# A change to a kernel

A Trainium2 kernel in Tile. Each change is traced through the code before it is run; then its result is given, and at the end why.

## The inputs

From the reference program:

~~~python
D_MODEL = 1024
BATCH = 1
SEQ = 1024
DEPTH = 2
CTX_LEN = 256
GRID_W = 64
Q_BLOCK = 128
ROPE_THETA = 10000.0
NORM_EPS = 1e-6
N_MIXERS = 2
GQA_HEADS = 16
GQA_KV_HEADS = 4
GQA_GROUP = GQA_HEADS // GQA_KV_HEADS
GQA_HEAD_DIM = 64
GQA_WIDTH = GQA_HEADS * GQA_HEAD_DIM
GQA_KV_WIDTH = GQA_KV_HEADS * GQA_HEAD_DIM
GQA_IN_COLS = 2 * GQA_KV_WIDTH + 2 * GQA_WIDTH
GQA_CTX_COLS = 2 * GQA_KV_WIDTH
MLA_HEADS = 16
MLA_NOPE = 64
MLA_ROPE = 32
MLA_V = 64
MLA_Q_LORA = 384
MLA_KV_LORA = 256
MLA_WIDTH = MLA_HEADS * MLA_V
MLA_CTX_COLS = MLA_KV_LORA + MLA_ROPE
MLA_IN_COLS = MLA_CTX_COLS + MLA_Q_LORA + MLA_WIDTH
kernel_name = "hybrid_gqa_mla_diffusion_block"
_drawn_inputs = setup_inputs
def setup_inputs(seed: int = 0) -> dict:
    key = jax.random.key(seed)
    ks = jax.random.split(key, 24)
    D = D_MODEL
    return {
        "x": _normal(ks[0], (BATCH, SEQ, D), 1.0),
        "c": _normal(ks[1], (BATCH, D), 1.0),
        "ctx": _normal(ks[2], (BATCH, CTX_LEN, D), 1.0),
        "c_ctx": _normal(ks[3], (D,), 1.0),
        "l0_w_mod": _normal(ks[4], (D, 3 * D), 0.5 * D ** -0.5),
        "l0_b_mod": _normal(ks[5], (3 * D,), 0.01),
        "l0_norm": _gain(ks[6], D),
        "l0_w_in": _normal(ks[7], (D, GQA_IN_COLS), D ** -0.5),
        "l0_q_norm": _gain(ks[8], GQA_HEAD_DIM),
        "l0_k_norm": _gain(ks[9], GQA_HEAD_DIM),
        "l0_w_out": _normal(ks[10], (GQA_WIDTH, D), GQA_WIDTH ** -0.5),
        "l1_w_mod": _normal(ks[11], (D, 3 * D), 0.5 * D ** -0.5),
        "l1_b_mod": _normal(ks[12], (3 * D,), 0.01),
        "l1_norm": _gain(ks[13], D),
        "l1_w_in": _normal(ks[14], (D, MLA_IN_COLS), D ** -0.5),
        "l1_kv_a_norm": _gain(ks[15], MLA_KV_LORA),
        "l1_w_kv_b": _normal(ks[16], (MLA_KV_LORA, MLA_HEADS * (MLA_NOPE + MLA_V)), MLA_KV_LORA ** -0.5),
        "l1_q_a_norm": _gain(ks[17], MLA_Q_LORA),
        "l1_w_q_b": _normal(ks[18], (MLA_Q_LORA, MLA_HEADS * (MLA_NOPE + MLA_ROPE)), MLA_Q_LORA ** -0.5),
        "l1_q_norm": _gain(ks[19], MLA_NOPE + MLA_ROPE),
        "l1_k_nope_norm": _gain(ks[20], MLA_NOPE),
        "l1_k_rope_norm": _gain(ks[21], MLA_ROPE),
        "l1_w_out": _normal(ks[22], (MLA_WIDTH, D), MLA_WIDTH ** -0.5),
    }
def setup_inputs(seed=0):
    import zlib
    import numpy as np
    out = dict(_drawn_inputs(seed))
    spreads = {}
    factors = {'ctx': 8.0,
     'c_ctx': 3.369,
     'l0_b_mod': 8.0,
     'l0_norm': 8.0,
     'l0_q_norm': 8.0,
     'l0_k_norm': 8.0,
     'l1_b_mod': 8.0,
     'l1_norm': 8.0,
     'l1_kv_a_norm': 8.0,
     'l1_q_a_norm': 8.0,
     'l1_w_q_b': 4.025,
     'l1_q_norm': 8.0,
     'l1_k_nope_norm': 8.0,
     'l1_k_rope_norm': 21.726}
    for name, (base, spread) in spreads.items():
        noise = np.random.default_rng([zlib.crc32(name.encode()), seed]).standard_normal(out[name].shape)
        drawn = base * np.exp(spread * noise) if base else spread * noise
        out[name] = __import__('jax').numpy.asarray(drawn.astype(out[name].dtype))
    for name, factor in factors.items():
        out[name] = (out[name] * factor).astype(out[name].dtype)
    return out
~~~

## The kernel

This version passes the check below. Parts that the changes do not touch are left out, as marked.

~~~python
from contextlib import ExitStack
import numpy as np
import concourse.bass as bass
import concourse.tile as tile
from concourse import mybir
from concourse.masks import make_identity
from concourse._compat import with_exitstack
F32 = mybir.dt.float32
F32R = mybir.dt.float32r
BF16 = mybir.dt.bfloat16
AF = mybir.ActivationFunctionType
ALU = mybir.AluOpType
AX = mybir.AxisListType
PSUM = bass.MemoryType.PSUM
DRAM = bass.MemoryType.DRAM
P = 128
D = 1024
KT = D // P
NL = 1024
NC = 256
NT = NL + NC
TL = NL // P
TT = NT // P
EPS = 1e-6
def raw(ap):
    return ap.bitcast(F32)
@with_exitstack
def hybrid_kernel(ctx: ExitStack, tc: tile.TileContext, ins: dict, out: bass.AP):
    nc = tc.nc
    pe, act, dve, pool, sp = nc.tensor, nc.scalar, nc.vector, nc.gpsimd, nc.sync
    x_in = ins["x"][0]
    ctx_in = ins["ctx"][0]
    const = ctx.enter_context(tc.tile_pool(name="const", bufs=1))
    dram = ctx.enter_context(tc.tile_pool(name="dram", bufs=1, space=DRAM))
    ring = ctx.enter_context(tc.tile_pool(name="ring", bufs=2))
    rawp = ctx.enter_context(tc.tile_pool(name="raw", bufs=3))
    sm_pool = ctx.enter_context(tc.tile_pool(name="sm", bufs=3))
    ident = const.tile([P, P], F32, name="ident")
# ... lines 39 to 45 stand in the diff
    q0h = dram.tile([8, P, NT], F32, name="q0h")
    q0l = dram.tile([8, P, NT], F32, name="q0l")
    k0h = dram.tile([2, P, NT], F32, name="k0h")
    k0l = dram.tile([2, P, NT], F32, name="k0l")
    q1h = dram.tile([16, 96, NL], F32, name="q1h")
    q1l = dram.tile([16, 96, NL], F32, name="q1l")
# ... lines 52 to 56 left out
    vd = [dram.tile([n, TT, P, 256], F32, name=f"vd{n}") for n in (1, 4)]
# ... lines 58 to 61 left out
    def split(hi, lo, src):
        act.copy(hi, src)
        dve.tensor_sub(lo, src, raw(hi))
    def mm3(ps, lh, ll, rh, rl, ks, first=True, last=True, between=None):
        ks = list(ks)
        for i, k in enumerate(ks):
# ... lines 68 to 72 left out
    def staged(items, *stages):
        items = list(items)
        held = {}
# ... lines 76 to 80 left out
    def later(item, held):
        return held
# ... lines 83 to 90 left out
        a = ring.tile([P, 4096], dtype, name="wa", tag="wa")
# ... lines 92 to 94 left out
    def sub_any(lo, a, b, share):
        lo_turn[0] += 1
        eng = dve if share and lo_turn[0] % share == 0 else pool
        eng.tensor_sub(lo, a, b)
    def load_weight(w, kt, c0, cols, share=2, slot=None, todo=None):
        a, b = slot or ring_pair()
        wh = a[:, : kt * cols].rearrange("p (k n) -> p k n", n=cols)
        wl = b[:, : kt * cols].rearrange("p (k n) -> p k n", n=cols)
        src = w[:, c0:c0 + cols].rearrange("(k p) n -> p k n", p=P)
        wid = min(cols, 1024)
        step = max(1, 1024 // cols)
        for k in range(0, kt, step):
            for c in range(0, cols, wid):
                n = min(step, kt - k)
                def piece(k=k, n=n, c=c):
                    r = rawp.tile([P, 1024], F32, name="wraw", tag="wraw")
                    rv = r[:, : n * wid].rearrange("p (k n) -> p k n", n=wid)
                    ks, cs = slice(k, k + n), slice(c, c + wid)
                    sp.dma_start(rv, src[:, ks, cs])
                    for j in range(n):
                        act.copy(wh[:, k + j, cs], rv[:, j, :])
                        sub_any(wl[:, k + j, cs], rv[:, j, :], raw(wh[:, k + j, cs]), share)
                if todo is None:
                    piece()
# ... lines 119 to 126 stand in the diff
    def cond_setup(sb, ps):
# ... lines 128 to 144 stand in the diff
            sp.dma_start(rows[32 * l:32 * l + 24, :], ins[f"l{l}_b_mod"].rearrange("(a p) -> a p", p=P))
            sp.dma_start(rows[32 * l + 24:32 * l + 32, :], ins[f"l{l}_norm"].rearrange("(a p) -> a p", p=P))
# ... lines 147 to 153 stand in the diff
            st = {}
            w = ins[f"l{l}_w_mod"]
# ... lines 156 to 178 stand in the diff
                    brow = rowp.tile([P, 512], F32, name="modbrow", tag="w512")[:2, :]
                    for r in range(2):
                        sp.dma_start(brow[r:r + 1, :],
                                     ins[f"l{l}_b_mod"][2 * D + cs.start:2 * D + cs.stop].rearrange("(o n) -> o n", o=1))
                    pg = ps_tp.tile([P, 512], F32, name="tp", tag="tp")[:2, :]
                    pe.matmul(pg, lhsT=fold, rhs=st["row"], start=True, stop=True)
                    dve.tensor_add(brow, pg, brow)
                    sp.dma_start(gated[l][:, cs], brow)
                    return
                t = ps_tp.tile([P, 512], F32, name="tp", tag="tp")
                for k in range(KT // 2):
                    pe.matmul(t[:, 2 * k:2 * k + 2], lhsT=st["row"][:, k * P:(k + 1) * P], rhs=fold, start=True, stop=True)
                tv = t[:, :KT].rearrange("p (k j) -> p k j", j=2)
                k0 = 4 * half
                ks = slice(k0, k0 + 4)
                bias = colsT[:, l, 8 * sec + k0:8 * sec + k0 + 4].unsqueeze(2).broadcast_to([P, 4, 2])
                if sec == 0:
                    dve.tensor_tensor(Bv[l][:, ks, :], tv, bias, op=ALU.add)
                else:
                    nw = colsT[:, l, 24 + k0:24 + k0 + 4].unsqueeze(2).broadcast_to([P, 4, 2])
                    s1 = const.tile([P, 4, 2], F32, name="mods1", tag="mods1")
                    dve.tensor_tensor(s1, tv, bias, op=ALU.add)
                    dve.scalar_tensor_tensor(A[l][:, ks, :], s1, 1.0, nw, op0=ALU.add, op1=ALU.mult)
            last = at_step - 1 + lag
# ... lines 203 to 208 left out
    def drain(gen):
# ... lines 210 to 217 left out
    def modulate(l, pair, xs, hT, ps_tp, tmpp, share=2, k2s=range(KT // 2)):
        cond = 1 if pair == 4 else 0
        hh, hl = hT[cond]
        cs = slice(0, 256) if cond else slice(pair * 256, pair * 256 + 256)
        for k2 in k2s:
# ... lines 223 to 233 left out
            hi = hh[:, 2 * k2:2 * k2 + 2, cs]
            act.copy(hi, hv)
            sub_any(hl[:, 2 * k2:2 * k2 + 2, cs], hv, raw(hi), share)
    def h_cols(hT, tt):
        hh, hl = hT[0 if tt < TL else 1]
        cs = slice((tt % TL) * P, (tt % TL + 1) * P)
        return (lambda k: hh[:, k, cs]), (lambda k: hl[:, k, cs])
    def alloc_hT(stl, stc, l):
        lat = stl.enter_context(tc.tile_pool(name=f"hlat{l}", bufs=1, reuse_waits="tile"))
        cxt = stc.enter_context(tc.tile_pool(name=f"hctx{l}", bufs=1, reuse_waits="tile"))
        return ((lat.tile([P, KT, NL], F32R, name="hh"), lat.tile([P, KT, NL], F32R, name="hl")),
                (cxt.tile([P, KT, NC], F32R, name="hhc"), cxt.tile([P, KT, NC], F32R, name="hlc")))
    def gate_slice(l, c, m, s0, n, w, hT, ps_mm, wk):
        hh, hl = hT[0 if s0 < NL else 1]
        hs = slice(s0 % NL, s0 % NL + n)
        ms = slice(m * P, (m + 1) * P)
        ps = ps_mm.tile([P, 512], F32, name="mm", tag="mm")
        mm3(ps[:, :n], lambda k: w[0][:, k, ms], lambda k: w[1][:, k, ms],
            lambda k: hh[:, k, hs], lambda k: hl[:, k, hs], range(KT))
        th = wk.tile([P, 512], F32, name="gth", tag="w512")
        act.activation(th[:, :n], ps[:, :n], AF.Tanh, scale=0.5)
        dve.scalar_tensor_tensor(th[:, :n], th[:, :n], 1.0, ps[:, :n], op0=ALU.add, op1=ALU.mult)
        sp.dma_start(sgd[l][4 * c + m, :, s0:s0 + n], th[:, :n])
    class Attention:
        def __init__(self, l, units, ops):
            self.l, self.units, self.ops = l, units, ops
            self.state = {}
            self.vcache = {}
            self.kcache = {}
            self.sm = sm_pool
            self.step = 0
            self.deferred = []
# ... lines 266 to 271 stand in the diff
            self.qp = st.enter_context(tc.tile_pool(name=f"qp{l}", bufs=self.ops["qbufs"], side="right", reuse_waits="tile"))
            self.ps_m = st.enter_context(tc.tile_pool(name=f"psm{l}", bufs=1, space=PSUM, side="right", reuse_waits="tile"))
        def open_late(self, st, stp):
# ... lines 275 to 291 stand in the diff
            kind, i = step
            m = self.ps_m.tile([P, 1024], F32, name="mx", tag="mx")
            if kind == "lat":
                for n in range(2):
                    pe.matmul(m[:, n * 512:(n + 1) * 512], lhsT=s["mq"][:, i * P:(i + 1) * P],
                              rhs=s["mk"][:, n * 512:(n + 1) * 512], start=True, stop=True)
                dve.reduce_max(s["mA"][:, i:i + 1], m, axis=AX.X)
            else:
# ... lines 300 to 302 left out
                              rhs=s["mk"][:, NL:NT], start=True, stop=True)
                dve.reduce_max(s["mB"][:, 4 * i:4 * i + 4], m.rearrange("p (a b) -> p a b", a=4), axis=AX.X)
        def do_shift(self, u):
            s = self.state[id(u)]
            c = s["mB"]
            if u["kind"] == "lat":
# ... lines 309 to 320 stand in the diff
            if u["kind"] == "lat":
                s["mA"] = self.sm.tile([P, 8], F32, name="mA", tag="mA")
            s["mB"] = self.sm.tile([P, 8], F32, name="mB", tag="mB")
            self.state[id(u)] = s
            if u["kind"] == "lat":
                self.todo += [(u, ("lat", i)) for i in range(8)]
            self.todo += [(u, ("ctx", 0)), (u, ("ctx", 1))]
            self.started += 1
        def maxima(self, upto, limit):
            while self.done < upto:
                if not self.todo:
                    if self.started >= min(limit, len(self.units)):
                        break
                    self.start_unit()
                u, m = self.todo.pop(0)
                self.done += 1
                self.do_max(u, m)
                if m == ("ctx", 1):
                    self.do_shift(u)
        def do_scores(self, u, kt):
            s = self.state[id(u)]
            ps = self.ps_s.tile([P, 1024], F32, name="st", tag="st")
            prods = self.ops["scores"](s, kt)
            for j, (lh, rf) in enumerate(prods):
                for n in range(2):
                    pe.matmul(ps[:, n * 512:(n + 1) * 512], lhsT=lh, rhs=rf(n),
                              start=(j == 0), stop=(j == len(prods) - 1))
            p = self.pp.tile([P, 1024], F32, name="p", tag="p")
            act.activation(p, ps, AF.Exp, scale=self.ops["scale"])
            self.add_up(u, kt, p)
            return p
        def add_up(self, u, kt, p):
# ... lines 353 to 372 stand in the diff
            if group[0][0] == kts[0]:
                s["av"] = self.ps_o.tile([P, 512], F32, name="av", tag="av")
                s["v"] = self.load_v(u)
            for kt, p in group:
                for n in range(2):
                    pe.matmul(s["av"][64 * n:64 * n + 64, :], lhsT=s["v"][:, kt, u["vc"]:u["vc"] + 64],
# ... lines 379 to 384 stand in the diff
        def run_deferred(self, upto):
            due = sorted((d for d in self.deferred if d[0] <= upto), key=lambda d: d[0])
            self.deferred = [d for d in self.deferred if d[0] > upto]
            for d in due:
                d[1]()
        def finish(self, u):
            l, op, sm = self.l, self.op, self.sm
            s = self.state.pop(id(u))
# ... lines 393 to 399 stand in the diff
                if lat:
                    r = slice(64 * u["par"], 64 * u["par"] + 64)
                    return [(slice(64 * n, 64 * n + 64), dst[u["pair"], r, 512 * n:512 * n + 512], lambda t: t)
                            for n in range(2)]
                g = u["g"]
                return [(slice(0, P), dst[2 * g:2 * g + 2, :, NL:].rearrange("a p n -> p a n"),
                         lambda t: t.rearrange("p (a n) -> p a n", a=2))]
            for rows, src, view in parts(sgd[l]):
                sp.dma_start(view(sg[rows, :]), src)
# ... lines 409 to 421 stand in the diff
                sp.dma_start(rrow.rearrange("o (a b) -> (o a) b", b=8), cr)
            def spread():
                for n in range(2):
                    sp.dma_start(rb[64 * n:64 * n + 64, :], rrow[n:n + 1, :].broadcast_to([64, 512]))
            def scale():
                pool.tensor_mul(rb, rb, sg)
                pool.tensor_mul(o, o, rb)
# ... lines 429 to 455 stand in the diff
        gb = {}
        def load(tt):
            oh = op.tile([P, KT, P], F32R, name="oh", tag="oh")
            ol = op.tile([P, KT, P], F32R, name="ol", tag="ol")
            xt = xp.tile([P, D], F32, name="xt", tag="xt")
            ys = [ps_y.tile([P, 512], F32, name="y", tag="mm") for _ in range(2)]
# ... lines 462 to 468 left out
        def load_o(tt, t, ks):
            oh, ol = t[:2]
            cs = slice(tt * P, (tt + 1) * P)
            sp.dma_start(raw(ol[:, ks, :]), od[l][ks, :, cs].rearrange("k p n -> p k n"))
            act.copy(oh[:, ks, :], raw(ol[:, ks, :]))
            dve.tensor_sub(ol[:, ks, :], raw(ol[:, ks, :]), raw(oh[:, ks, :]))
        def mult(t, ks, first, last):
            oh, ol, xt, ys = t
            for n in range(2):
                wh, wl = ws[n]
                mm3(ys[n], lambda k: oh[:, k, :], lambda k: ol[:, k, :],
                    lambda k: wh[:, k, :], lambda k: wl[:, k, :], ks, first, last)
        def add(tt, t):
            oh, ol, xt, ys = t
            cond = 0 if tt < TL else 1
            for n in range(2):
                ns = slice(n * 512, (n + 1) * 512)
                yt = op.tile([P, 512], F32, name="yt", tag="yt")
                dve.tensor_mul(yt, ys[n], gb[cond][:, ns])
                (dve if n else pool).tensor_add(xt[:, ns], xt[:, ns], yt)
                if tt == nt - 1 and by_half:
                    sink(tt, xt, ns)
            if not (tt == nt - 1 and by_half):
                sink(tt, xt)
        ready = [load(tt) for tt in range(together)]
        for tt, t in enumerate(ready):
            load_o(tt, t, slice(0, KT - 1))
        started()
        for tt, t in enumerate(ready):
            load_o(tt, t, slice(KT - 1, KT))
        for tt, t in enumerate(ready):
            load_x(tt, t)
        for t in ready:
            mult(t, range(KT - 1), True, False)
        for tt in range(together):
            mult(ready[tt], range(KT - 1, KT), False, True)
            add(tt, ready[tt])
        for tt in range(together, nt):
            t = load(tt)
            load_o(tt, t, slice(0, KT))
            load_x(tt, t)
            mult(t, range(KT), True, True)
            add(tt, t)
    w_in0 = ins["l0_w_in"]
    st0 = ExitStack()
    stP = ExitStack()
    ps_mm = stP.enter_context(tc.tile_pool(name="psmm0", bufs=3, space=PSUM, reuse_waits="tile"))
    stT = ExitStack()
# ... lines 517 to 522 stand in the diff
    small = stR.enter_context(tc.tile_pool(name="sml0", bufs=3, **right))
    xs_all = {}
    def load_pair(pair):
        xs_all[pair] = []
        for j in range(2):
            tt = 2 * pair + j
            xt = xp.tile([P, D], F32, name="xt", tag="xt")
            src = x_in[tt * P:(tt + 1) * P, :] if tt < TL else ctx_in[(tt - TL) * P:(tt - TL + 1) * P, :]
            sp.dma_start(xt, src)
            norm_rows(xt, small)
            xs_all[pair].append(xt)
    def proj_part(ps, tt, w, cols, ks, first, last, between=None):
        lh, ll = h_cols(hT, tt)
        mm3(ps[:, :cols], lh, ll, lambda k: w[0][:, k, :], lambda k: w[1][:, k, :], ks, first, last, between)
    lat = st0.enter_context(tc.tile_pool(name="hlat0", bufs=1, reuse_waits="tile"))
# ... lines 538 to 548 stand in the diff
                next(gen)
            cols_setup(xp, ps_tp)
            for _ in range(4):
                next(gen)
            load_pair(0)
            for _ in range(5):
                next(gen)
        wkv = load_weight(w_in0, KT, 0, 512)
        for _ in range(4):
            next(gen)
        modulate(0, 0, xs_all[0], hT, ps_tp, wk, 1, range(2))
# ... lines 560 to 563 left out
        modulate(0, 1, xs_all[1], hT, ps_tp, wk, 1, range(2))
        begun[2] = ps_mm.tile([P, 512], F32, name="mm", tag="mm")
        proj_part(begun[2], 2, wkv, 512, range(4), True, False)
        drain(gen)
    cxt = st0.enter_context(tc.tile_pool(name="hctx0", bufs=1, reuse_waits="tile"))
    hT[1] = (cxt.tile([P, KT, NC], F32R, name="hhc"), cxt.tile([P, KT, NC], F32R, name="hlc"))
    for pair in range(2):
        modulate(0, pair, xs_all[pair], hT, ps_tp, wk, 1, range(2, 4))
    tab = stR.enter_context(tc.tile_pool(name="tab0", bufs=1, **right))
# ... lines 573 to 614 left out
    def head_store(qn, nh, tt, dst_h, dst_l, pair0):
# ... lines 616 to 622 left out
        cs = slice(tt * P, (tt + 1) * P)
        sp.dma_start(dst_h[pair0:pair0 + npair, :, cs].rearrange("a p n -> p a n"), raw(th[:, :npair, :]))
        sp.dma_start(dst_l[pair0:pair0 + npair, :, cs].rearrange("a p n -> p a n"), raw(tl[:, :npair, :]))
    def proj_tile(tt, w, cols, between=None):
        part = begun.pop(tt, None)
        ps = ps_mm.tile([P, 512], F32, name="mm", tag="mm") if part is None else part
        proj_part(ps, tt, w, cols, range(KT) if part is None else range(4, KT), part is None, True, between)
        return ps
    def kv_stage(tt, _):
        if tt % 2 == 0 and 2 <= tt and tt + 2 < TT:
# ... lines 633 to 635 left out
        v = wk.tile([P, 512], F32, name="v0", tag="w512")
        act.copy(v[:, :256], ps[:, 256:512])
        sp.dma_start(vd[0][0, tt], v[:, :256])
        if tt % 2 == 0 and 2 <= tt and tt + 2 < TT:
            modulate(0, tt // 2 + 1, xs_all[tt // 2 + 1], hT, ps_tp, wk)
        return kn
    staged(range(TT), kv_stage, lambda tt, kn: head_store(kn, 4, tt, k0h, k0l, 0))
    wq0 = load_weight(w_in0, KT, 512, 512)
    stR.close()
    stR = ExitStack()
    tabs["q"] = rope_gain("q", stR.enter_context(tc.tile_pool(name="tabq0", bufs=1, **right)))
# ... lines 647 to 659 stand in the diff
            return head_norm(ps, 8, tt, tabs["q"])
        staged(range(TT), first, lambda tt, qn: head_store(qn, 8, tt, q0h, q0l, 4 * c))
    wq1 = load_weight(w_in0, KT, 1024, 512)
    q_chunk(0, wq0)
    q_chunk(1, wq1)
    drain(mods)
    wg0 = load_weight(w_in0, KT, 1536, 512)
    stR.close()
    stT.close()
    wg1 = load_weight(w_in0, KT, 2048, 512)
    def l0_load(u, at):
        qp, kp = at.qp, at.kp
        g = u["g"]
        r = slice(64 * (g % 2), 64 * (g % 2) + 64)
        lat = u["kind"] == "lat"
        if g not in at.kcache:
            KA = kp.tile([P, NT], F32R, name="KA", tag="KA")
            KB = kp.tile([65, NT], F32R, name="KB", tag="KB")
            sp.dma_start(raw(KA[0:64, :]), k0h[g // 2, r, :])
            sp.dma_start(raw(KA[64:128, :]), k0l[g // 2, r, :])
            sp.dma_start(raw(KB[0:64, :]), k0h[g // 2, r, :])
            pool.memset(raw(KB[64:65, :]), 1.0)
            at.kcache[g] = dict(KA=KA, KB=KB)
        KA, KB = at.kcache[g]["KA"], at.kcache[g]["KB"]
        QA = qp.tile([P, NL], F32R, name="QA", tag="QA")
        QB = qp.tile([65, NL], F32R, name="QB", tag="QB")
        if lat:
            h = u["h"]
            r = slice(64 * (h % 2), 64 * (h % 2) + 64)
            for j in range(2):
                sp.dma_start(raw(QA[64 * j:64 * j + 64, :]), q0h[h // 2, r, :NL])
            sp.dma_start(raw(QB[0:64, :]), q0l[h // 2, r, :NL])
        else:
            for par in range(2):
                r = slice(64 * par, 64 * par + 64)
                cs = slice(512 * par, 512 * par + 512)
                sh = q0h[2 * g:2 * g + 2, r, NL:].rearrange("a p n -> p a n")
                sl = q0l[2 * g:2 * g + 2, r, NL:].rearrange("a p n -> p a n")
                for j in range(2):
                    sp.dma_start(raw(QA[64 * j:64 * j + 64, cs]).rearrange("p (a n) -> p a n", a=2), sh)
                sp.dma_start(raw(QB[0:64, cs]).rearrange("p (a n) -> p a n", a=2), sl)
        return dict(KA=KA, KB=KB, QA=QA, QB=QB, mq=QA, mk=KA, crow=QB[64:65, :])
    def l0_scores(s, kt):
        ks = slice(kt * P, (kt + 1) * P)
        return [(s["KA"][:, ks], lambda n: s["QA"][:, n * 512:(n + 1) * 512]),
                (s["KB"][:, ks], lambda n: s["QB"][:, n * 512:(n + 1) * 512])]
    units = []
    for g in range(4):
        of_g = []
# ... lines 709 to 724 stand in the diff
    at.open_early(stE)
    at.start_unit()
    with tc.tile_pool(name="wkg0b", bufs=2, **right) as wkg:
# ... lines 728 to 734 stand in the diff
    st0.close()
    pieces = []
# ... lines 737 to 743 stand in the diff
    stl, stc, stP = ExitStack(), ExitStack(), ExitStack()
    stT = ExitStack()
    rpsum = dict(space=PSUM, reuse_waits="tile")
    ps_mm = stP.enter_context(tc.tile_pool(name="psmm1", bufs=4, **rpsum))
    ps_tp = stT.enter_context(tc.tile_pool(name="pstp1", bufs=4, **rpsum))
    with ExitStack() as st:
        op = st.enter_context(tc.tile_pool(name="opp0", bufs=2, **right))
        xp = st.enter_context(tc.tile_pool(name="xpp0", bufs=4, **right))
        gp = st.enter_context(tc.tile_pool(name="gp0", bufs=1, **right))
        wk = st.enter_context(tc.tile_pool(name="wk1a", bufs=3, **right))
        small = st.enter_context(tc.tile_pool(name="sml1a", bufs=3, **right))
        hold = []
        hT1 = []
        def flush(upto):
            while len(hold) >= upto and hold:
                pair, xs = hold.pop(0)
                modulate(1, pair, xs, hT1[0], ps_tp, wk)
        xs_of = {}
        def sink0(tt, xt):
# ... lines 763 to 765 left out
            xs_of.setdefault(tt // 2, []).append(xt)
# ... lines 767 to 799 left out
    with ExitStack() as st:
        tab = st.enter_context(tc.tile_pool(name="tab1a", bufs=1, **right))
        wk = st.enter_context(tc.tile_pool(name="wk1b", bufs=6, **right))
# ... lines 803 to 838 left out
        def kv_latent(tt, kn):
            cs = slice(tt * P, (tt + 1) * P)
# ... lines 841 to 856 left out
        def kv_expand(tt, kv):
            kvh, kvl = kv
            held, todo = [], []
# ... lines 860 to 882 left out
        def kv_store(tt, held):
            cs = slice(tt * P, (tt + 1) * P)
# ... lines 885 to 896 left out
        with in_order(mybir.EngineType.DVE):
            staged(range(TT), kv_compress, kv_latent, later, later, kv_expand, kv_store)
    stc.close()
    def l1_load(u, at):
        qp, kp = at.qp, at.kp
        h = u["h"]
        r = slice(64 * (h % 2), 64 * (h % 2) + 64)
# ... lines 904 to 907 left out
        sp.dma_start(raw(KH[0:64, :]), k1h[h // 2, r, :])
        sp.dma_start(raw(KH[64:96, :]), kr1h)
        pool.memset(raw(KH[96:97, :]), 1.0)
        sp.dma_start(raw(QH[0:96, :]), q1h[h])
        sp.dma_start(raw(KL[0:64, :]), k1l[h // 2, r, :])
        sp.dma_start(raw(KL[64:96, :]), kr1l)
        sp.dma_start(raw(QL), q1l[h])
        return dict(KH=KH, KL=KL, QH=QH, QL=QL, mq=QH[0:96, :], mk=KH[0:96, :], crow=QH[96:97, :])
    def l1_scores(s, kt):
        ks = slice(kt * P, (kt + 1) * P)
        return [(s["KH"][0:96, ks], lambda n: s["QL"][:, n * 512:(n + 1) * 512]),
                (s["KL"][:, ks], lambda n: s["QH"][0:96, n * 512:(n + 1) * 512]),
                (s["KH"][:, ks], lambda n: s["QH"][:, n * 512:(n + 1) * 512])]
    units = []
# ... lines 922 to 931 stand in the diff
        sg2 = st.enter_context(tc.tile_pool(name="stg1b", bufs=2, **right))
        latp = st.enter_context(tc.tile_pool(name="latp1b", bufs=3, **right))
        wqp = st.enter_context(tc.tile_pool(name="wqp", bufs=1, **right))
        small = st.enter_context(tc.tile_pool(name="sml1c", bufs=3, **right))
        tab = st.enter_context(tc.tile_pool(name="tab1c", bufs=1, **right))
        cwq = tab.tile([P, TL, 96], F32, name="cwq")
# ... lines 938 to 946 left out
        wqa = load_weight(w_in1, KT, 288, 384)
        def q_compress(tt, _):
            ps = proj1(tt, wqa, 384)
            ss = small.tile([P, 1], F32, name="qass", tag="qass")
            sq = wk.tile([P, 512], F32, name="sq", tag="w512")
            act.activation(sq[:, :384], ps[:, :384], AF.Square, accum_out=ss)
            rs = rstd_of(small, ss, 384, "qa")
            qn = wk.tile([P, 512], F32, name="qan", tag="w512")
            dve.scalar_tensor_tensor(qn[:, :384], ps[:, :384], rs, w_qa, op0=ALU.mult, op1=ALU.mult)
            return qn
        def q_latent(tt, qn):
            cs = slice(tt * P, (tt + 1) * P)
# ... lines 959 to 967 left out
        def q_fetch(tt, _):
            cs = slice(tt * P, (tt + 1) * P)
# ... lines 970 to 974 left out
        def q_expand(tt, c, w, lat):
            qah, qal = lat
            held = []
            for q4 in range(2):
                ns = slice(384 * q4, 384 * q4 + 384)
# ... lines 980 to 1001 left out
        def q_store(tt, c, held):
            cs = slice(tt * P, (tt + 1) * P)
# ... lines 1004 to 1019 left out
        def store(c):
            return lambda tt, held: q_store(tt, c, held)
        def gate(plan):
            def fn(tt, held):
                for _ in range(plan[tt]):
                    gate_slice(1, 0, *todo_g.pop(0), 512, wg, hT, ps_mm, wk)
                return held
            return fn
        todo_g = list(slices)
        staged(range(TL), q_compress, q_latent, later, expand(0), gate((0, 0, 0, 0, 0, 1, 1, 1)), later, store(0))
        wqb.append(load_weight(ins["l1_w_q_b"], 3, 768, 768))
        wg1 = load_weight(w_in1, KT, 1184, 512)
        staged(range(TL), q_fetch, expand(1), gate((0, 1, 0, 1, 0, 1, 1, 1)), store(1))
    stQ.close()
    stT.close()
    at.open_early(stE)
    with tc.tile_pool(name="wkg1", bufs=4, **right) as wkg:
        at.start_unit()
        for c, m, s0 in [(0, *v) for v in todo_g] + [(1, *v) for v in slices]:
            gate_slice(1, c, m, s0, 512, (wg, wg1)[c], hT, ps_mm, wkg)
            at.maxima(at.done + 3, 2)
            at.step += 1
            at.run_deferred(at.step)
    stP.close()
    stl.close()
    pieces = []
# ... lines 1046 to 1052 stand in the diff
        op = st.enter_context(tc.tile_pool(name="opp1", bufs=4, **right))
        xp = st.enter_context(tc.tile_pool(name="xpp1", bufs=3, **right))
        gp = st.enter_context(tc.tile_pool(name="gp1", bufs=1, **right))
        ps_y = st.enter_context(tc.tile_pool(name="psy1", bufs=6, **rpsum))
        def sink1(tt, xt, ns=slice(0, D)):
            sp.dma_start(out[0, tt * P:(tt + 1) * P, ns], xt[:, ns])
        def started1():
            at.flush()
            stL.close()
        out_proj(1, wo, lambda tt: x1d[tt * P:(tt + 1) * P, :], sink1, TL, op, xp, gp, ps_y, 3, started1, True)
_INS = ["x", "c", "ctx", "c_ctx", "l0_w_mod", "l0_b_mod", "l0_norm", "l0_w_in", "l0_q_norm", "l0_k_norm", "l0_w_out",
        "l1_w_mod", "l1_b_mod", "l1_norm", "l1_w_in", "l1_kv_a_norm", "l1_w_kv_b", "l1_q_a_norm", "l1_w_q_b",
        "l1_q_norm", "l1_k_nope_norm", "l1_k_rope_norm", "l1_w_out"]
def _rope(rot_dim):
    f = np.float32
    row = np.repeat(np.arange(NL // 64, dtype=f), 64)
    col = np.tile(np.arange(64, dtype=f), NL // 64)
    axis = rot_dim // 2
    inv = np.power(f(10000.0), -np.arange(0, axis, 2, dtype=f) / f(axis)).astype(f)
    ar, ac = row[:, None] * inv[None, :], col[:, None] * inv[None, :]
    ang = np.concatenate([ar, ar, ac, ac], axis=-1).astype(f)
# ... lines 1074 to 1091 left out
~~~

## The check

Each version is built for the chip and then run in the instruction-level simulator with its race detector on. The run must end, and the outputs must be finite and agree with the reference within bounds. A version can fail by a data race, a semaphore race, a deadlock, NaN or inf, wrong values, a read of memory that it has not written, or a refusal by the build. The simulator fills memory that was never written with NaN and refuses most reads of bytes that still belong to an earlier tile. Tile gives a tile its slot at its first write; tiles of one tag take their slots in the order in which the code first writes them, while other ready work may be reordered; a deadlock over slots is found when the kernel is built. The race detector takes semaphore waits and drains, with what follows from them, as order. Queue order serves between TensorE's matmuls and transposes, except in the row-tile case below; on another engine it does not order a compute instruction's write after an earlier compute instruction's read, whatever the distance. It also counts as data races, when nothing orders them, two engines on one PSUM bank and 32-partition quadrant, reads included; two matmuls from different row tiles of one tiling mode into one bank and quadrant; and two Pool instructions in which different Q7 cores both read or both write the same 16 partitions, the cores being counted from each operand's start partition. A wait on an engine's compute instruction covers its earlier compute instructions. Most reads of SBUF or PSUM bytes last written under another tensor's name are refused, padding included.

## Change 1, to the kernel above

~~~diff
--- before.py
+++ after.py
@@ -39,7 +39,7 @@
     make_identity(nc, ident)
     mhalf = const.tile([P, 8], F32, name="mhalf")
     pool.memset(mhalf, -0.5)
-    twos = const.tile([P, 64], F32, name="twos")
+    twos = const.tile([P, 32], F32, name="twos")
     pool.memset(twos, 2.0)
     x1d = dram.tile([NT, D], F32, name="x1d")
     gated = [dram.tile([2, D], F32, name=f"gated{i}") for i in range(2)]
@@ -119,8 +119,7 @@
                 else:
                     todo.append(piece)
         return wh, wl
-    s4 = const.tile([P, KT, 4], F32R, name="s4")
-    fold = const.tile([4, 2], F32, name="fold")
+    fold = const.tile([P, 2], F32, name="fold")
     colsT = const.tile([P, 2, 32], F32, name="colsT")
     A = [const.tile([P, KT, 2], F32, name=f"A{i}") for i in range(2)]
     Bv = [const.tile([P, KT, 2], F32, name=f"B{i}") for i in range(2)]
@@ -128,17 +127,14 @@
         rows = sb.tile([P, 1024], F32, name="condrows", tag="xt")[:16, :P]
         sp.dma_start(rows[0:8, :], ins["c"][0].rearrange("(a p) -> a p", p=P))
         sp.dma_start(rows[8:16, :], ins["c_ctx"].rearrange("(a p) -> a p", p=P))
-        dve.tensor_add(fold, ident[0:4, 0:2], ident[0:4, 2:4])
+        dve.reduce_sum(fold, ident.rearrange("p (j i) -> p i j", j=4)[:, 0:2, :], axis=AX.X)
         t = ps.tile([P, 512], F32, name="tp", tag="tp")[:, :16]
         pe.transpose(t, rows, ident[:16, :16])
         th = const.tile([P, 16], F32, name="condth")
         act.activation(th, t, AF.Tanh, scale=0.5)
         u = const.tile([P, 16], F32, name="condu")
         dve.scalar_tensor_tensor(u, th, 1.0, t, op0=ALU.add, op1=ALU.mult)
-        dve.tensor_scalar(u, u, 0.5, None, op0=ALU.mult)
-        uv = u.rearrange("p (j k) -> p k j", k=KT)
-        dve.tensor_copy(s4[:, :, 0:2], uv)
-        dve.tensor_sub(s4[:, :, 2:4], uv, raw(s4[:, :, 0:2]))
+        dve.tensor_scalar(s32[:, :, 0:2], u.rearrange("p (j k) -> p k j", k=KT), 0.5, None, op0=ALU.mult)
     def cols_setup(sb, ps):
         rows = sb.tile([P, 1024], F32, name="colrows", tag="xt")[:64, :P]
         for l in range(2):
@@ -147,7 +143,7 @@
         t = ps.tile([P, 512], F32, name="tp", tag="tp")[:, :64]
         pe.transpose(t, rows, ident[:64, :64])
         dve.tensor_copy(colsT, t.rearrange("p (l j) -> p l j", l=2))
-    def mod_sections(which, tiles, rowp, ps_mod, ps_tp, share, lag):
+    def mod_sections(which, pool_of, bufs, rowp, ps_mod, ps_tp, lag):
         plan = {}
         at_step = 0
         for l, sec, half in which:
@@ -156,23 +152,20 @@
             cs = slice(half * 512, half * 512 + 512)
             for k in range(KT):
                 def load(k=k, st=st, w=w, c0=sec * D + half * 512):
-                    r, hi, lo = tiles()
-                    sp.dma_start(r, w[k * P:(k + 1) * P, c0:c0 + 512])
-                    act.copy(hi, r)
-                    sub_any(lo, r, raw(hi), share)
-                    st[k] = (hi, lo)
-                def mult(k=k, st=st):
-                    if k == 0:
-                        st["pm"] = ps_mod.tile([4, 512], F32, name="pm", tag="pm")
-                    hi, lo = st.pop(k)
-                    for src in (hi, lo):
-                        pe.matmul(st["pm"], lhsT=s4[:, k, :], rhs=src,
-                                  start=(k == 0 and src is hi), stop=(k == KT - 1 and src is lo))
+                    st[k] = pool_of.tile([P, 512], F32, name="mraw", tag="mraw", bufs=bufs)
+                    sp.dma_start(st[k], w[k * P:(k + 1) * P, c0:c0 + 512])
                 plan.setdefault(at_step, []).append(load)
-                plan.setdefault(at_step + lag, []).append(mult)
                 at_step += 1
+                if k % 4 == 3:
+                    def mult(ks=range(k - 3, k + 1), st=st):
+                        if ks[0] == 0:
+                            st["pm"] = ps_mod.tile([P, 512], F32, name="pm", tag="pm")
+                        for q in ks:
+                            c = 32 * (q % 4)
+                            pe.matmul(st["pm"][c:c + 32, :], lhsT=s32[:, q, :], rhs=st.pop(q), start=q < 4, stop=q >= 4)
+                    plan.setdefault(at_step - 1 + lag, []).append(mult)
             def rows(st=st, half=half):
-                st["row"] = rowp.tile([P, 512], F32, name="modrow", tag="w512")[:4, :]
+                st["row"] = rowp.tile([P, 512], F32, name="modrow", tag="w512")
                 (act.copy if half else dve.tensor_copy)(st["row"], st["pm"])
             def end(st=st, l=l, sec=sec, half=half, cs=cs):
                 if sec == 2:
@@ -266,6 +259,7 @@
             self.started = 0
             self.done = 0
             self.todo = []
+            self.spare = None
         def open_early(self, st):
             l = self.l
             self.kp = st.enter_context(tc.tile_pool(name=f"kp{l}", bufs=self.ops["kbufs"], side="right", reuse_waits="tile"))
@@ -275,17 +269,18 @@
             l = self.l
             self.op = st.enter_context(tc.tile_pool(name=f"op{l}", bufs=2, reuse_waits="tile"))
             self.vp = stp.enter_context(tc.tile_pool(name=f"vp{l}", bufs=1 + l, reuse_waits="tile"))
-            self.pp = stp.enter_context(tc.tile_pool(name=f"pp{l}", bufs=6, reuse_waits="tile"))
+            self.pp = stp.enter_context(tc.tile_pool(name=f"pp{l}", bufs=8, reuse_waits="tile"))
             self.ap = stp.enter_context(tc.tile_pool(name=f"ap{l}", bufs=2, reuse_waits="tile"))
             self.rd = st.enter_context(tc.tile_pool(name=f"rd{l}", bufs=4, space=DRAM))
             self.ps_s = stp.enter_context(tc.tile_pool(name=f"pss{l}", bufs=2, space=PSUM, reuse_waits="tile"))
             self.ps_o = stp.enter_context(tc.tile_pool(name=f"pso{l}", bufs=2, space=PSUM, reuse_waits="tile"))
         def load_v(self, u):
-            key = u["vg"]
+            key, w = u["vg"], self.ops["vw"]
             if key not in self.vcache:
-                v = self.vp.tile([P, TT, 256], F32, name="v", tag="v")
-                sp.dma_start(v, vd[self.l][key].rearrange("t p n -> p t n"))
-                self.vcache = {key: v}
+                v = self.vp.tile([P, TT, w], F32, name="v", tag="v")
+                c0 = key[1]
+                sp.dma_start(v, vd[self.l][key[0]].rearrange("t p n -> p t n")[:, :, c0:c0 + w])
+                self.vcache[key] = v
             return self.vcache[key]
         def do_max(self, u, step):
             s = self.state[id(u)]
@@ -309,12 +304,14 @@
                 c = self.sm.tile([P, 8], F32, name="mC", tag="mC")
                 dve.tensor_max(c, s["mA"], s["mB"])
             def turn():
-                t = self.ps_m.tile([P, 1024], F32, name="mx", tag="mx")
+                t = self.spare
+                if t is None:
+                    t = self.ps_m.tile([P, 1024], F32, name="mx", tag="mx")
                 pe.transpose(t[:8, :P], c, ident)
                 r = self.sm.tile([8, P], F32R, name="crow", tag="crow")
                 dve.tensor_scalar(r, t[:8, :P], -1.0, None, op0=ALU.mult)
                 sp.dma_start(raw(s["crow"]), raw(r))
-            self.later((1, turn))
+            self.later((2, turn))
         def start_unit(self):
             u = self.units[self.started]
             s = self.ops["load"](u, self)
@@ -353,20 +350,27 @@
             s = self.state[id(u)]
             i = u["kts"].index(kt)
             sums = s.setdefault("sums", {})
+            tail = u is self.units[-1]
             last = i == len(u["kts"]) - 1
-            who = "d" if i % 4 == 2 or last else "p"
-            eng = dve if who == "d" else pool
+            by_dve = i % 2 == 1 or i > 5 if tail else i in (1, 3, 5)
             def add(who, p):
                 if who not in sums:
                     sums[who] = (p, False)
                     return
                 a, own = sums[who]
                 t = a if own else self.ap.tile([P, 1024], F32, name="ac" + who, tag="ac" + who)
-                eng.tensor_add(t, a, p)
+                if who == "p":
+                    pool.tensor_add(t, a, p)
+                else:
+                    for n in range(2):
+                        ns = slice(n * 512, n * 512 + 512)
+                        dve.tensor_add(t[:, ns], a[:, ns], p[:, ns])
                 sums[who] = (t, True)
-            add(who, p)
-            if last and len(sums) == 2:
-                add("d", sums["p"][0])
+            add("d" if by_dve else "p", p)
+            if last:
+                a, b = ("d", "p") if tail or len(u["kts"]) == 2 else ("p", "d")
+                add(a, sums[b][0])
+                s["total"] = sums[a][0]
         def do_av(self, u, group):
             s = self.state[id(u)]
             kts = u["kts"]
@@ -379,6 +383,7 @@
                               rhs=p[:, n * 512:(n + 1) * 512], start=kt == kts[0], stop=kt == kts[-1])
             if group[-1][0] == kts[-1]:
                 self.finish(u)
+                self.spare = s["av"]
         def later(self, *stages):
             for gap, fn in stages:
                 self.deferred.append((self.step + gap, fn))
@@ -393,7 +398,6 @@
             lat = u["kind"] == "lat"
             o = op.tile([P, 512], F32, name="os", tag="os")
             act.copy(o, s["av"])
-            total = s["sums"]["d"][0]
             rb = op.tile([P, 512], F32, name="rb", tag="rb")
             sg = op.tile([P, 512], F32, name="sg", tag="sg")
             def parts(dst):
@@ -409,13 +413,13 @@
             rrow = self.rd.tile([2, 512], F32, name="rrow", tag="rrow")
             cs = sm.tile([P, 8], F32, name="cs", tag="cs")
             def total_up():
-                t = self.ps_o.tile([P, 512], F32, name="av", tag="av")
-                for n in range(2):
-                    pe.matmul(t[64 * n:64 * n + 64, :], lhsT=twos, rhs=total[:, n * 512:(n + 1) * 512],
+                t = s["av"]
+                for q in range(4):
+                    pe.matmul(t[32 * q:32 * q + 32, :256], lhsT=twos, rhs=s["total"][:, q * 256:q * 256 + 256],
                               start=True, stop=True)
-                act.copy(rb, t)
-                for n in range(2):
-                    sp.dma_start(cs[64 * n:64 * n + 64, :], rb[64 * n:64 * n + 1, :])
+                act.copy(rb[:, :256], t[:, :256])
+                for q in range(4):
+                    sp.dma_start(cs[32 * q:32 * q + 32, :], rb[32 * q:32 * q + 1, :256])
             def invert():
                 cr = sm.tile([P, 8], F32, name="cr", tag="cr")
                 dve.reciprocal(cr, cs)
@@ -429,27 +433,30 @@
             def store():
                 for rows, dst, view in parts(od[l]):
                     sp.dma_start(dst, view(o[rows, :]))
-            self.later((2, total_up), (4, invert), (5, spread), (6, scale), (8, store))
+            self.later((self.lag, total_up), (self.lag + 2, invert), (self.lag + 4, spread), (self.lag + 6, scale),
+                       (self.lag + 8, store))
+        lag = 4
         def run(self, lead, ahead, extra):
             held = []
             base = self.step
+            pairs = [(t, u, u["kts"][i:i + 2]) for t, u in enumerate(self.units) for i in range(0, len(u["kts"]), 2)]
             with in_order(mybir.EngineType.PE):
-                for t, u in enumerate(self.units):
-                    for i, kt in enumerate(u["kts"]):
-                        if i == 0:
-                            self.load_v(u)
-                        p = self.do_scores(u, kt)
-                        self.run_deferred(self.step)
-                        self.maxima(self.step - base + 1 + lead, t + 1 + ahead)
-                        if len(held) == 2:
-                            self.do_av(held[0][0], [h[1] for h in held])
-                            held = []
-                        held.append((u, (kt, p)))
-                        if extra and self.step - base >= 5 and (self.step - base) % 3 == 2:
-                            extra.pop(0)()
-                        self.step += 1
-                self.do_av(held[0][0], [h[1] for h in held])
-                self.run_deferred(self.step + 2)
+                for t, u, kts in pairs:
+                    if kts[0] == u["kts"][0]:
+                        for v in self.units[t:t + 2]:
+                            self.load_v(v)
+                    self.maxima(self.step - base + 1 + lead, t + 1 + ahead)
+                    if len(held) == 2:
+                        self.do_av(*held.pop(0))
+                    self.run_deferred(self.step)
+                    self.maxima(self.step - base + 2 + lead, t + 1 + ahead)
+                    held.append((u, [(kt, self.do_scores(u, kt)) for kt in kts]))
+                    if extra and self.step - base >= 5:
+                        extra.pop(0)()
+                    self.step += 2
+                for h in held:
+                    self.do_av(*h)
+            self.run_deferred(self.step + self.lag)
         def flush(self):
             self.run_deferred(1 << 30)
     def out_proj(l, ws, resid, sink, nt, op, xp, gp, ps_y, together, started, by_half):
@@ -517,6 +524,8 @@
     ps_tp = stT.enter_context(tc.tile_pool(name="pstp0", bufs=3, space=PSUM, reuse_waits="tile"))
     ps_mod = stT.enter_context(tc.tile_pool(name="psmod0", bufs=2, space=PSUM, reuse_waits="tile"))
     right = dict(side="right", reuse_waits="tile")
+    s32 = stT.enter_context(tc.tile_pool(name="conds", bufs=1, **right)).tile([P, KT, 32], F32, name="s32")
+    pool.memset(s32, 0.0)
     stR = ExitStack()
     xp = stR.enter_context(tc.tile_pool(name="xp0", bufs=4, **right))
     wk = stR.enter_context(tc.tile_pool(name="wk0", bufs=5, **right))
@@ -538,11 +547,7 @@
     hT = [(lat.tile([P, KT, NL], F32R, name="hh"), lat.tile([P, KT, NL], F32R, name="hl")), None]
     begun = {}
     with tc.tile_pool(name="modw", bufs=1, reuse_waits="tile") as mp:
-        def mod_tiles():
-            return (mp.tile([P, 512], F32, name="mraw", tag="mraw", bufs=6),
-                    mp.tile([P, 512], F32R, name="mhi", tag="mhi", bufs=4),
-                    mp.tile([P, 512], F32R, name="mlo", tag="mlo", bufs=4))
-        gen = mod_sections(((0, 0, 0), (0, 1, 0), (0, 0, 1), (0, 1, 1)), mod_tiles, wk, ps_mod, ps_tp, 2, 0)
+        gen = mod_sections(((0, 0, 0), (0, 1, 0), (0, 0, 1), (0, 1, 1)), mp, 12, wk, ps_mod, ps_tp, 0)
         with in_order(mybir.EngineType.PE):
             cond_setup(xp, ps_tp)
             for _ in range(KT - 1):
@@ -647,13 +652,9 @@
     wk = stR.enter_context(tc.tile_pool(name="wk0q", bufs=6, **right))
     sg2 = stR.enter_context(tc.tile_pool(name="stg0q", bufs=2, **right))
     small = stR.enter_context(tc.tile_pool(name="sml0q", bufs=3, **right))
-    mp = stR.enter_context(tc.tile_pool(name="modw2", bufs=3, **right))
-    def mod_tiles2():
-        return (mp.tile([P, 512], F32, name="mraw", tag="mraw", bufs=4),
-                mp.tile([P, 512], F32R, name="mhi", tag="mhi"),
-                mp.tile([P, 512], F32R, name="mlo", tag="mlo"))
-    mods = mod_sections([(l, sec, n) for l, sec in ((0, 2), (1, 0), (1, 1), (1, 2)) for n in range(2)], mod_tiles2, wk,
-                        ps_mod, ps_tp, 2, 2)
+    mp = stR.enter_context(tc.tile_pool(name="modw2", bufs=1, **right))
+    mods = mod_sections([(l, sec, n) for l, sec in ((0, 2), (1, 0), (1, 1), (1, 2)) for n in range(2)], mp, 8, wk,
+                        ps_mod, ps_tp, 2)
     def q_chunk(c, w):
         def first(tt, _):
             ps = proj_tile(tt, w, 512, lambda k: k % 2 and (c or tt >= 3) and next(mods, None))
@@ -709,16 +710,16 @@
         for j in range(2):
             for par in range(2):
                 of_g.append(dict(kind="lat", g=g, h=4 * g + 2 * j + par, pair=2 * g + j, par=par,
-                                 vg=0, vc=64 * g, kts=list(range(TT))))
+                                 vg=(0, 0), vc=64 * g, kts=list(range(TT))))
         units += of_g
-    ctxu = [dict(kind="ctx", g=g, vg=0, vc=64 * g, kts=[8, 9]) for g in range(4)]
+    ctxu = [dict(kind="ctx", g=g, vg=(0, 0), vc=64 * g, kts=[8, 9]) for g in range(4)]
     for g, pos in ((0, 4), (1, 9), (3, 18), (2, 19)):
         units.insert(pos, ctxu[g])
     def gate_path(l, c, w, hT, nt, ps_mm, wk):
         for m in range(4):
             for s0 in range(0, nt, 512):
                 gate_slice(l, c, m, s0, min(512, nt - s0), w, hT, ps_mm, wk)
-    at = Attention(0, units, dict(scale=0.125, load=l0_load, scores=l0_scores, kbufs=2, qbufs=3))
+    at = Attention(0, units, dict(scale=0.125, load=l0_load, scores=l0_scores, kbufs=2, qbufs=3, vw=256))
     stE = ExitStack()
     with tc.tile_pool(name="wkg0a", bufs=4, **right) as wkg:
         gate_path(0, 0, wg0, hT, NT, ps_mm, wkg)
@@ -728,7 +729,7 @@
         for m in range(4):
             for s0 in range(0, NT, 512):
                 gate_slice(0, 1, m, s0, min(512, NT - s0), wg1, hT, ps_mm, wkg)
-                at.maxima(at.done + 1, 2)
+                at.maxima(at.done + (2 if s0 == 0 and m % 2 else 1), 2)
                 at.step += 1
                 at.run_deferred(at.step)
     stP.close()
@@ -737,7 +738,7 @@
     wo = [load_weight(ins["l0_w_out"], KT, 512 * n, 512, 0, todo=pieces) for n in range(2)]
     stL, stLP = ExitStack(), ExitStack()
     at.open_late(stL, stLP)
-    at.run(12, 2, pieces)
+    at.run(14, 2, pieces)
     stLP.close()
     stE.close()
     w_in1 = ins["l1_w_in"]
@@ -922,10 +923,10 @@
     for p_ in range(8):
         for par in range(2):
             h = 2 * p_ + par
-            units.append(dict(kind="lat", h=h, pair=p_, par=par, vg=h // 4, vc=64 * (h % 4),
+            units.append(dict(kind="lat", h=h, pair=p_, par=par, vg=(h // 4, 128 * (h // 2 % 2)), vc=64 * par,
                               kts=list(range(TT))))
     at = Attention(1, units, dict(scale=float(96 ** -0.5), load=l1_load, scores=l1_scores,
-                                  kbufs=3, qbufs=3))
+                                  kbufs=3, qbufs=3, vw=128))
     stE = ExitStack()
     with ExitStack() as st:
         wk = st.enter_context(tc.tile_pool(name="wk1c", bufs=8, **right))
@@ -1046,7 +1047,7 @@
     wo = [load_weight(ins["l1_w_out"], KT, 512 * n, 512, 0, todo=pieces) for n in range(2)]
     stL, stLP = ExitStack(), ExitStack()
     at.open_late(stL, stLP)
-    at.run(13, 2, pieces)
+    at.run(14, 2, pieces)
     stLP.close()
     stE.close()
     with ExitStack() as st:
~~~

### Trace

1. The hunks, in order.
- `twos` shrinks to [P, 32]. `s4` goes. `fold` becomes [P, 2], a DVE reduce over `ident`.
- `cond_setup` writes `s32[:, :, 0:2]`.
- `mod_sections`: raw F32 weights under tag "mraw", `pm` [P, 512], four 32-column matmuls per group, a 128-row `row`.
- `Attention`: `spare`; `pp` bufs 6 to 8; `v` of width `vw`, cached without eviction; `turn` writes the spare `av` tile, gap 2.
- `add_up`: new DVE/Pool split, `s["total"]`.
- `do_av` sets `spare`. `finish`: `total_up` writes into `s["av"]`, gaps from `lag = 4`.
- `run`: pairs, step += 2, two pairs held, last `run_deferred` outside `in_order`.
- New pool `conds`; mraw bufs 12 and 8; keys `vg`, `vc`, `vw`; lead 14; one extra maximum on two gate calls.

2. `fold`. The view "p (j i) -> p i j", j=4, has i of 32. Sliced to 0:2, the sum over j gives 1 where p % 32 == i, shape [P, 2]. `pm` rows 32c+0 and 32c+1 hold the partial products of q = c and q = c+4, and rows 32c+2 to 32c+31 hold products with the columns zeroed by `pool.memset(s32, 0.0)`. Multiplying by `fold` adds the four quadrants. The values are right.

3. Do the `pm` groups clear each other? q=0..3 start in quadrants 0..3 of one bank, and q=4..7 add in the same quadrants with start False. The Trainium skill's PSUM page says `first_mm` clears bank × the quadrants written, so each start touches only its own quadrant. All use K=128, hence one row tile. The copy reads all 128 rows, all written. Closed.

4. `s32` lifetime: its pool enters `stT` before the `stR` pools on the right side. `drain(mods)` precedes `stR.close()` and `stT.close()`, so stack order holds. Modw goes from 28 KiB to 24, modw2 from 20 to 16, with 1 KiB added for `s32`.

5. Attention space. Layer 1: `pp` +8 KiB; `vp` was 2 × 10 KiB and is now 2 × 5 KiB, so the net is −2 KiB. Layer 0: +8 KiB, with `kp` 20, `qp` 24, `vp` 10, against layer 1's 30, 24, 10. Layer 0 is thus the smaller, and layer 1 shrank against the passing code. Closed. PSUM: `ps_s` 4 banks, `ps_o` 2, `ps_m` 2, eight in all.

6. V cache. Layer 1: h = 2p+par, column 128*(p%2)+64*par equals 64*(h%4). Keys run contiguously. At t=3 the prefetch writes key (1,0) over (0,0), whose readers, units 0 and 1, had their last AV in code before; the held pairs are of unit 2. No old key returns. Closed.

7. `add_up`. Lat unit: i=1,3,5 go to "d", the rest to "p", and at i=9 "d" joins "p". Ctx unit: i=0 "p", i=1 "d", then "d" gets "p". `s["total"]` is set before `finish`. Each unit allocates at most one "acp" and one "acd".

8. `total_up` indices: quadrant q gets columns 256q to 256q+255. `cs[32q:32q+32, :]` takes 256 values as 32 × 8, so row-major order into `rrow` is kept. `spread` reads row n as columns 512n onward, as before. Right.

9. Maxima lead: the gate loop makes 12 calls with +1, two of them +2, giving done = 14, and `run(14, ...)` starts at 15. Unit 1's maxima end at done = 20, reached at step 4; its `turn` is due at 6 and its scores begin at 10. The crow is written in time.

10. `av` slots: `ps_o` has bufs=2. Let n be the iteration and 2n the step above base. `if len(held) == 2: self.do_av(*held.pop(0))` issues the AV of pair n−2 in iteration n, and `self.run_deferred(self.step)` follows it.
Lat to lat: unit 0 has pairs 0-4. Its `av` is first written at n=2, and it finishes at n=6 (step 12). `total_up` is due at step 16, n=8. Unit 1 takes slot two at n=7; unit 2 wants slot one at n=12. Only two are live.

11. Does the same hold across a ctx unit? `units.insert(4, ctxu[0])` puts a two-tile unit after four lat units. Pairs 0-19 are units 0-3, pair 20 is ctx0, pairs 21-25 are the next lat unit (unit 5).
- n=21, step 42: the AV of pair 19 finishes unit 3; `total_up` is due at 46.
- n=22, step 44: the AV of pair 20 allocates and finishes ctx0's `av` in the other slot; its `total_up` is due at 48. `run_deferred(44)` does not reach unit 3's.
- n=23, step 46: `do_av` on pair 21 comes first. `group[0][0] == kts[0]` holds, so `s["av"] = self.ps_o.tile(...)` and its matmul are written in code before `run_deferred(46)`.
At that point unit 3's `av` still has accessors to come: `t = s["av"]`, four `pe.matmul(t[32 * q:...])` and `act.copy(rb[:, :256], t[:, :256])`. ctx0's `av` also has its own to come. That is three live tiles for two slots.

12. Can the scheduler issue unit 3's `total_up` earlier and so free the slot? Its inputs, `s["total"]` and the copied-out `av`, are ready. But both it and unit 5's AV stand inside `with in_order(mybir.EngineType.PE):`. The body of `in_order` is left out; by its name and use it keeps TensorE instructions in code order. Then unit 5's first AV matmul waits for the release of unit 3's tile, the release waits for unit 3's `total_up` matmuls, and those wait behind unit 5's AV matmul. That is a cycle. The earlier `total_up` took a fresh tile, and its `av` tile ended at `act.copy(o, s["av"])`, so no such cycle existed.

13. The tail has the same shape: the last lat unit finishes in the final iteration, then both held ctx units run `do_av` before any `total_up`. There, however, the closing `self.run_deferred(self.step + self.lag)` is outside `in_order`, so those matmuls may move ahead. This place is doubtful on its own. Step 11 does not have that escape.

14. `op` slots: unit 3 finishes at 42 and stores at 54; ctx0 stores at 56; unit 5 finishes at 54, before `run_deferred(54)`. A third "os" is wanted before the store is issued in code, but that store is a DMA outside the TensorE order and may be scheduled ahead. No cycle is shown there.

15. `spare`: a `turn` takes the latest finished `av`. ctx0's tile is spare from n=22 to unit 5's finish at n=27, and its slot is wanted by unit 6 at n=28. No extra fault.

16. Weighing: the numerics of `fold`, `s32`, `vg` and `total_up` check out, and so does space. The fault met first is the slot cycle at layer 0's first ctx unit, three `av` tiles against two slots with the freeing matmuls ordered behind the waiting one. The forecast is a deadlock found at build; the remaining doubt is the unseen body of `in_order`.

Verdict before the run: it deadlocks (chance of passing: 14 in 100).

### Result

The version deadlocked.

~~~text
DeadlockException: Deadlock detected!
Tile wraw_7698 (needed by I-7699, InstDMACopy from kernel.py::113) is waiting for a slot of tag 'wraw' (without tag= or offset=, a tile's tag is its name) of pool 'raw' (bufs=3); all of that tag's slots are held by wraw_7674, wraw_7682, wraw_7690.
Tile wa_7672 (needed by I-7676, InstTensorCopy from kernel.py::115) is waiting for a slot of tag 'wa' (without tag= or offset=, a tile's tag is its name) of pool 'ring' (bufs=2); all of that tag's slots are held by wa_3376, wa_3378.
Tile sg_4463 (needed by I-4464, InstDMACopy from kernel.py::412) is waiting for a slot of tag 'sg' (without tag= or offset=, a tile's tag is its name) of pool 'op0' (bufs=2); all of that tag's slots are held by sg_4226, sg_4263.
Tile QA_4532 (needed by I-4534, InstDMACopy from kernel.py::691) is waiting for a slot of tag 'QA' (without tag= or offset=, a tile's tag is its name) of pool 'qp0' (bufs=3); all of that tag's slots are held by QA_3982, QA_4169, QA_4337.
Tile QB_4533 (needed by I-4536, InstDMACopy from kernel.py::692) is waiting for a slot of tag 'QB' (without tag= or offset=, a tile's tag is its name) of pool 'qp0' (bufs=3); all of that tag's slots are held by QB_3983, QB_4170, QB_4338.
Tile KB_5545 (needed by I-5549, InstMemset from kernel.py::682) is waiting for a slot of tag 'KB' (without tag= or offset=, a tile's tag is its name) of pool 'kp0' (bufs=2); all of that tag's slots are held by KB_3977, KB_4802.
Tile av_4298 (needed by I-4299, InstMatmult from kernel.py::382) is waiting for a slot of tag 'av' (without tag= or offset=, a tile's tag is its name) of pool 'pso0' (bufs=2); all of that tag's slots are held by av_4070, av_4255.
Tile KA_5544 (needed by I-5546, InstDMACopy from kernel.py::679) is waiting for a slot of tag 'KA' (without tag= or offset=, a tile's tag is its name) of pool 'kp0' (bufs=2); all of that tag's slots are held by KA_3976, KA_4801.
[cut]
~~~

## Trying a fix

Steps 11 and 12 found it: `av_4298`, the matmul at kernel.py::382, waits in `pso0` (bufs=2), held by `av_4070` and `av_4255`. A repair must write unit 3's `total_up` before unit 5's AV. Step 13's tail needs the same order. The message is cut.

~~~diff
--- before.py
+++ after.py
@@ -447,7 +447,7 @@
                             self.load_v(v)
                     self.maxima(self.step - base + 1 + lead, t + 1 + ahead)
+                    self.run_deferred(self.step)
                     if len(held) == 2:
                         self.do_av(*held.pop(0))
-                    self.run_deferred(self.step)
                     self.maxima(self.step - base + 2 + lead, t + 1 + ahead)
                     held.append((u, [(kt, self.do_scores(u, kt)) for kt in kts]))
@@ -456,5 +456,7 @@
                     self.step += 2
                 for h in held:
+                    self.run_deferred(self.step)
                     self.do_av(*h)
+                    self.step += 2
             self.run_deferred(self.step + self.lag)
         def flush(self):
~~~

At step 46 unit 3's `total_up` now precedes unit 5's first AV, leaving two live `av` tiles. In the tail the last lat unit's `total_up` precedes the second context unit's AV. The closing call still reaches every `total_up` before `stLP.close()`. `acp`, `acd`, `p` and `v` counts fit their slots. Three `os` tiles in the tail rely on stores outside TensorE order, as in the passing kernel. A hidden race or second deadlock remains possible. Chance of passing: 77 in 100.

The patched version passed the check.

The run confirms that the patch cures the deadlock; the patched version was not run on a chip. Both hunks ran together, so "Step 13's tail needs the same order" is not shown: before the patch those sums stood after the `in_order` block. The tail hunk may add more order than needed, and it gives up some freedom to reorder there. The "must" in "A repair must write unit 3's `total_up` before unit 5's AV" is too strong. Giving `total_up` and `turn` tiles other than the unit's `av` again, as before the change, is not ruled out, though it was not run. The change's reused tile, pairs and `lag = 4` all stay.

## Why change 1 failed

The deciding rule is tile liveness against `bufs=2`, taken in code order: an access that a slot's release waits for may not stand, in an enforced engine order, behind the write that needs that slot. For unit 3's tile those accesses are the `total_up` matmuls; the last reader, `act.copy(rb[:, :256], t[:, :256])`, depends on them. It comes from slots being given at first write, together with `in_order`. Before the change, `total_up` took its own tile, and the unit's `av` ended at `act.copy(o, s["av"])`.

On a chip. The build stops while the instructions are being ordered, so no program exists and nothing reaches a chip.

The trace in hindsight. Step 11 decided it, and its counts hold: finishes at 42 and 44, sums due at 46 and 48, unit 5's AV at 46. Step 12 rested on the left-out body of `in_order`; the deadlock over "av" and the passing run bear it out.

The patched run leaves step 13's doubt open. The patched version also issues the last lat unit's `total_up` before the second held ctx unit's AV, so its run does not test the order that the step describes.

Step 14 speaks of "os", which the printed part of the message does not list; that part lists "sg". Unit 3's last access to its "sg" is in `scale`, due at 52, before unit 5's finish at 54, and `scale` needs `total_up`, so that wait likely follows from the "av" cycle. The patched version keeps two "os" slots but issues unit 3's store at 54 before unit 5's finish, so it does not test step 14's order for those units. Its tail does want a third "os" before the last lat unit's store is issued in code, and it passed. Step 7 is incomplete: its split for a lat unit is wrong for layer 1's last unit, where `tail` is true. There i=1, 3, 5 and 6 to 9 go to "d", and at i=9 "p" joins "d"; `s["total"]` is still the full sum. The sums in steps 5, 9 and 10 recount correctly.

To carry over. When a deferred step starts to reuse a tile that earlier ended sooner, list by step number the first write and last access of every tile of that tag, with the shortest unit between two long ones. Check that, inside an enforced engine order, each access that a slot's release waits for is issued before the write that needs the slot.
